# A change to a kernel

A Trainium2 kernel in raw Bass. Each change is traced through the code before it is run; then its result is given, and at the end why.

## The inputs

From the reference program:

~~~python
D_MODEL = 1024
BATCH = 1
SEQ = 512
DEPTH = 1
NSA_HEADS = 8
NSA_GROUPS = 2
HEADS_PER_GROUP = NSA_HEADS // NSA_GROUPS
HEAD_DIM = 64
NSA_WIDTH = NSA_HEADS * HEAD_DIM
KV_WIDTH = NSA_GROUPS * HEAD_DIM
CMP_BLOCK = 32
CMP_STRIDE = 16
CMP_HIDDEN = 256
SEL_BLOCK = 64
SEL_TOPK = 16
WINDOW = 512
Q_BLOCK = 64
ROPE_THETA = 10000.0
FORCED_SCORE = 1.0e4
NEG = -1.0e30
S5_WIDTH = D_MODEL // 2
S5_GROUP = 16
S5_GROUPS = S5_WIDTH // S5_GROUP
S5_STATE = 64
DT_MIN = 1.0e-3
DT_MAX = 1.0e-1
N_BRANCHES = 2
RMS_EPS = 1.0e-6
D_IN = NSA_WIDTH + 6 * KV_WIDTH + 3 * NSA_HEADS + NSA_WIDTH + 2 * S5_WIDTH + N_BRANCHES * D_MODEL
kernel_name = "hybrid_nsa_s5_gated_block"
~~~

The reference program's inputs, by name, type and shape:

~~~text
x: float32 [1, 512, 1024]
norm_g: float32 [1, 1024]
w_in: float32 [1, 1024, 4888]
cmp_pos_k: float32 [1, 32, 64]
cmp_pos_v: float32 [1, 32, 64]
cmp_w1_k: float32 [1, 2048, 256]
cmp_w2_k: float32 [1, 256, 64]
cmp_w1_v: float32 [1, 2048, 256]
cmp_w2_v: float32 [1, 256, 64]
s5_lam_re: float32 [1, 32, 64]
s5_lam_im: float32 [1, 32, 64]
s5_log_dt: float32 [1, 32]
s5_b_re: float32 [1, 32, 64, 16]
s5_b_im: float32 [1, 32, 64, 16]
s5_c_re: float32 [1, 32, 16, 64]
s5_c_im: float32 [1, 32, 16, 64]
s5_d: float32 [1, 512]
w_glu: float32 [1, 512, 512]
b_glu: float32 [1, 512]
w_proj_nsa: float32 [1, 512, 1024]
w_proj_s5: float32 [1, 512, 1024]
w_out: float32 [1, 1024, 1024]
final_g: float32 [1024]
~~~

## The kernel

This version passes the check below. Parts that the changes do not touch are left out, as marked.

~~~python
from contextlib import ExitStack
import concourse.bass as bass
from concourse import mybir
F32 = mybir.dt.float32
F32R = mybir.dt.float32r
ALU = mybir.AluOpType
ACT = mybir.ActivationFunctionType
AX_X = mybir.AxisListType.X
P = 128
T, D = 512, 1024
NT = T // P
KT = D // P
HEADS, GROUPS, DH = 8, 2, 64
HPG = HEADS // GROUPS
NC = 32
S5W = 512
SG, SC, SN = 32, 16, 64
# ... lines 18 to 21 left out
GP = SG // 2
# ... lines 23 to 28 left out
COL = dict(q=0, kc=512, vc=640, ksl=768, vsl=896, kwi=1024, vwi=1152, gl=1280, gn=1304, u=1816, gs=2328,
           mga=2840, mgb=3864)
VAL_N = 2 * P + 3 * HEADS
NRAW, NSPLIT = 3, 2
BLK = 1024
def weight_blocks():
    b = [(f"u{t}", 1) for t in range(4)] + [(f"q{t}", 1) for t in range(4)]
    b += [(n, 1) for n in ("ksl", "kwi", "kc", "vc", "val0", "val1", "val2", "gs0", "gs1")]
    b += [(n, 1) for n in ("gs2", "gs3", "gn0", "gn1", "gn2", "glu0", "gn3", "glu1")]
    for dp in range(4):
        parts = [(f"pb{dp}", 1), (f"mgb{2 * dp}", 1), (f"mgb{2 * dp + 1}", 1)]
        b += parts[1:] + parts[:1] if dp == 0 else parts
        b += [(f"pa{dp}", 1), (f"mga{2 * dp}", 1), (f"mga{2 * dp + 1}", 1)]
# ... lines 42 to 49 stand in the diff
TILE_SETS = ((3,), (0, 1), (2,))
def attention_steps():
    return [(r, b, tiles) for r in range(HPG) for b in range(2) for tiles in TILE_SETS]
def width(tiles):
    return sum(P * (i + 1) for i in tiles)
def tile_offsets(tiles):
    return [(i, width(tiles[:k])) for k, i in enumerate(tiles)]
VAL_KT = [(0, 3), (3, 6), (6, 8)]
FILL = dict(gn1=(1, 4), gn2=(7, 10), glu0=(12, 13), glu1=(15, 16), gn3=(18, 20), glu2=(22, 23), glu3=(24, 25),
            MB0=(26, 27))
FILL_BANK = dict(glu3=0, MB0=1)
def fill_pieces():
    at = {}
    for job, (s0, s1) in FILL.items():
        n = 4 if job[:3] == "glu" else KT
# ... lines 65 to 68 left out
D_TERM_AT, GELU_AT, Z_SPLIT_AT = (4, 5), (5, 6), (6, 7)
LAG = 3
def bank_plan():
    uses, reads, jobs = [0] * 8, [0] * 8, {}
    def use(job, bank, nreads=1, nfills=1):
        before = reads[bank]
# ... lines 75 to 78 left out
    def pj(job, nreads=1, banks=tuple(range(8))):
        use(job, banks[ring[0] % len(banks)], nreads)
        ring[0] += 1
    for kt in range(KT):
# ... lines 83 to 88 left out
    for r in range(2):
        use(f"CT{r}", 3 + r, 3)
# ... lines 91 to 100 left out
    for m, b in enumerate((4, 0, 1, 2)):
# ... lines 102 to 127 left out
    steps = attention_steps()
    NS = len(steps)
# ... lines 130 to 139 left out
        for job in FILL:
# ... lines 141 to 143 left out
    for dp in range(4):
        for kind in ("MB", "B", "A", "MA") if dp == 0 else ("B", "MB", "A", "MA"):
            for d in (2 * dp, 2 * dp + 1):
                if f"{kind}{d}" not in FILL:
# ... lines 148 to 155 left out
def build_program(nc, a, out):
    blocks = weight_blocks()
    block_at = {n: k for k, (n, _) in enumerate(blocks)}
    split_at, k_split = {}, 0
    for n, split in blocks:
        if split:
            split_at[n] = k_split
            k_split += 1
    split_names = [n for n, s in blocks if s]
    steps = attention_steps()
    NS = len(steps)
    pieces = fill_pieces()
    rows_before = [2 * sum(len(t) for _, _, t in steps[:s]) for s in range(NS + 1)]
    J = bank_plan()
    ctx = ExitStack()
    with ctx:
        def sb(name, shape, dt=F32):
            return ctx.enter_context(nc.sbuf_tensor(name, shape, dt))
        def shared(name, size, *sets):
            made = {}
            for tensors in sets:
                with ExitStack() as once:
                    for n, shape, dt in tensors:
                        made[n] = once.enter_context(nc.sbuf_tensor(n, shape, dt))
            sb(name, [P, size])
            return made
        hT_hi = sb("hT_hi", [P, KT, T], F32R)
        hT_lo = sb("hT_lo", [P, KT, T], F32R)
        raw = sb("raw", [P, NRAW, BLK])
        w_hi = sb("w_hi", [P, NSPLIT, BLK], F32R)
        w_lo = sb("w_lo", [P, NSPLIT, BLK], F32R)
        m = shared("room_x", 4096,
                   [("x_sb", [P, NT, D], F32)],
                   [("u_perm", [P, 4, CH, NCH], F32), ("probT", [P, 4, T], F32)],
                   [("below_w1", [P, 4, T], F32), ("w1_even", [P, 2, 4, 256], F32)],
                   [("r_sb", [P, NT, D], F32)])
        x_sb, u_perm, probT, w1_even, r_sb = (m[n] for n in ("x_sb", "u_perm", "probT", "w1_even", "r_sb"))
        qr = sb("qr", [P, HPG, T])
        m = shared("room_q", 2048, [("qn", [P, HPG, T], F32)], [("tmp", [P, 4, T], F32)])
        qn, tmp = m["qn"], m["tmp"]
        sg_nsa = tmp[:, 2:4, :]
        m = shared("room_k", 1024, [("bb", [P, 2, GP, SC], F32)], [("kr", [P, 2, T], F32)], [("gfin", [P, D], F32)])
        bb, kr, gfin = m["bb"], m["kr"], m["gfin"]
        m = shared("room_v", 1024, [("c_nat", [P, 2, 4, SN], F32)],
                   [("v_tok", [P, NT, 2, P], F32)])
# ... lines 201 to 207 stand in the diff
                   [("w1_odd", [P, 2, 4, 256], F32), ("Y_sb", [P, GP, NCH], F32)],
                   [("oT_hi", [P, 4, T], F32R), ("oT_lo", [P, 4, T], F32R)])
        W, pb_sb, k_swap, w1_odd, Y_sb, oT_hi, oT_lo = (
            m[n] for n in ("W", "pb_sb", "k_swap", "w1_odd", "Y_sb", "oT_hi", "oT_lo"))
        m = shared("room_2", 4096,
                   [("b_rows", [P, 2, P, SC], F32)],
                   [("E_re", [P, GP, CH, SC], F32), ("E_nim", [P, GP, CH, SC], F32), ("WT", [P, GP, P], F32)],
                   [("prob", [P, 4, GROUPS, T], F32)],
                   [("m_hi", [P, KT, T], F32R)])
        b_rows, E, WT, prob, m_hi = m["b_rows"], (m["E_re"], m["E_nim"]), m["WT"], m["prob"], m["m_hi"]
        m = shared("room_3", 2 * GP * (RUN + 1) * NRUN,
                   [("X", [P, 2, GP, RUN + 1, NRUN], F32)],
                   [("z_hi", [P, 4, T], F32R), ("z_lo", [P, 4, T], F32R)],
                   [("m_lo", [P, KT, T], F32R)])
        X, z_hi, z_lo, m_lo = m["X"], m["z_hi"], m["z_lo"], m["m_lo"]
        m = shared("room_4", 4096,
                   [("rows", [P, 7, P], F32), ("dt_in", [P, 2], F32)],
                   [("TT", [P, GP, CH, SC], F32), ("below_u", [P, 1024], F32), ("U_sh", [P, GP, NCH], F32)],
                   [("yT", [P, 4, T], F32)],
                   [("f_hi", [P, 4, T], F32R), ("f_lo", [P, 4, T], F32R)])
        par_rows, dt_in = m["rows"], m["dt_in"]
        TT, U_sh, yT, f_hi, f_lo = (m[n] for n in ("TT", "U_sh", "yT", "f_hi", "f_lo"))
        m = shared("room_t", 2048, [("rope", [P, 3, T], F32)], [("z", [P, 4, T], F32)])
        rope, z = m["rope"], m["z"]
        m = shared("room_m", 2048, [("q_swap", [P, HPG, T], F32)], [("sg_s5", [P, 4, T], F32)])
        q_swap, sg_s5 = m["q_swap"], m["sg_s5"]
        m = shared("room_5", 640, [("KR", [P, GP, SC], F32), ("shift", [P, CH - 1, P], F32)],
                   [("hidn", [GROUPS * NC, 2, 256], F32)])
        KR, shift, hidn = m["KR"], m["shift"], m["hidn"]
        m = shared("room_6", 512, [("CS", [P, SG, SC], F32)], [("v_blk", [P, GROUPS, HPG * DH], F32)])
# ... lines 238 to 244 stand in the diff
        d_col, bias_glu = pcol[:, 80:84], pcol[:, 84:88]
        powers_sb = sb("powers", [P, 2 * (CH + RUN + RUN2) * GP])
        pwt = sb("pwt", [P, 2, 2, CH, GP])
        hid = sb("hid", [P, 2, 2, GROUPS * NC])
        w2 = sb("w2", [P, 2, 2, DH])
        kcT = sb("kcT", [P, GROUPS, NC])
        cmask = sb("cmask", [P, 2, NT, NC])
        gate = sb("gate", [P, NT, HEADS, 3])
        nmax_c = sb("nmax_c", [P, NT, HEADS])
        den_c = sb("den_c", [P, NT, HEADS])
        coef_c = sb("coef_c", [P, NT, HEADS])
        nmax = sb("nmax", [P, 4, GROUPS, 2])
        den = sb("den", [P, 4, GROUPS, 2])
        coef = sb("coef", [P, 4, GROUPS, 2])
        g_in = sb("g_in", [P, KT])
        half_bias = sb("half_bias", [P, 4])
        rms = sb("rms", [P, 6, NT])
        ssq4 = sb("ssq4", [P, NT, 4])
# ... lines 263 to 265 left out
        for n, count in (("pw", CH), ("pq", RUN), ("ps", RUN2)):
            first = sum(2 * c * GP for _, c in table_at.values())
# ... lines 268 to 274 left out
        def sem(name):
            return ctx.enter_context(nc.semaphore(name))
        filled = [sem(f"bank{i}_filled") for i in range(8)]
        drained = [sem(f"bank{i}_drained") for i in range(8)]
        x_in = [sem(f"x{i}_in") for i in range(NT)]
        ident_in, consts_in, rows_in, dt_row_in, dt_spread, b_in, c_in, cmp_in, x_again, gfin_in, g_in_loaded = (sem(n) for n in (
            "ident_in", "consts_in", "rows_in", "dt_row_in", "dt_spread", "b_in", "c_in", "cmp_in", "x_again", "gfin_in", "g_in_loaded"))
        raw_full = [sem(f"raw{i}_full") for i in range(NRAW)]
        hi_done, lo_done, part_used = (sem(n) for n in ("w_hi_done", "w_lo_done", "w_part_used"))
        xs3_done = sem("x3_scaled")
        ssq_done, var_done, sqrt_done, xs_done, hhi_done = (sem(n) for n in (
            "ssq_done", "variance_done", "sqrt_done", "x_scaled", "hT_hi_done"))
        dve, act = sem("dve_chain"), sem("act_chain")
        s5_dt, s5_arg, s5_act, bb_built, w_first, w_built, e_built = (sem(n) for n in (
            "s5_dt", "s5_arguments", "s5_functions", "bb_built", "W_first_lag", "W_built", "E_built"))
        u_out, u_in, scan_done, y_out, y_in, yd_done, z_done, z_split = (sem(n) for n in (
            "u_scratch_out", "U_in", "scan_done", "y_scratch_out", "y_in", "y_with_D", "z_done",
            "z_split"))
# ... lines 293 to 300 stand in the diff
        y_ready = [sem(f"out{i}_low_ready") for i in range(NT)]
        y_high_ready = [sem(f"out{i}_high_ready") for i in range(NT)]
        zhi_done, fhi_done = sem("z_hi_done"), sem("f_hi_done")
        kc_zero = sem("kcT_zeroed")
        w1_in, compressed = [sem("w1_even_in"), sem("w1_odd_in")], sem("compressed")
        ohi_done = sem("oT_hi_done")
        inv_done = sem("inverse_root_done")
        u_scr = nc.dram_tensor("u_scratch", (S5W, CH, NCH), F32, kind="Internal").ap()
        y_scr = nc.dram_tensor("y_scratch", (S5W, CH, NCH), F32, kind="Internal").ap()
        w4 = W[:, :, :, :].rearrange("p (q r) e c -> p r q e c", r=2)
        def bk(job):
            return bank[J[job][0]]
        def open_bank(eng, job):
            b, before, _, _ = J[job]
# ... lines 315 to 318 left out
        def wait_fill(eng, job):
            b, _, fills, _ = J[job]
            eng.wait_ge(filled[b], fills)
        def drain(ins, job):
            ins.then_inc(drained[J[job][0]], 1)
        def wait_copied(eng, job):
            b, before, _, _ = J[job]
            eng.wait_ge(drained[b], before + 1)
        def wait_drained(eng, job):
            b, _, _, reads = J[job]
            eng.wait_ge(drained[b], reads)
        def last_job(name):
            base = name.rstrip("0123456789")
            n = name[len(base):]
            if base == "glu":
                return f"glu{2 * int(n) + 1}"
# ... lines 335 to 347 left out
        part_at = {n: k + 1 for k, n in enumerate(n for n, _ in blocks if last_job(n) is None)}
# ... lines 349 to 354 left out
        for k, (n, _) in enumerate(blocks):
# ... lines 356 to 381 left out
        def view(buf, s, dims):
            return buf[:, s, 0:dims[0] * dims[1]].rearrange("p (k n) -> p k n", n=dims[1])
        def wdims(name):
            return block_source(name)[1]
        def split_views(name):
            dims = wdims(name)
            if name == "wo3_1":
                return [f[:, 0:2, :].rearrange("p a t -> p (a t)").rearrange("p (k n) -> p k n", n=dims[1]) for f in (f_hi, f_lo)]
            return [view(w, slot(name), dims) for w in (w_hi, w_lo)]
# ... lines 391 to 393 left out
        def _(sp):
# ... lines 395 to 400 left out
            def u_from_scratch():
                sp.wait_ge(u_out, 64)
                by_pos = u_scr.rearrange("(q r c) s k -> r s c q k", r=2, c=SC)
                for par in range(2):
                    for e in range(CH):
                        row = SN * par + SC * e
                        sp.dma_start(U_sh[row:row + SC], by_pos[par, CH - 1 - e]).then_inc(u_in, 16)
            def y_through_scratch():
# ... lines 409 to 411 left out
                for par in range(2):
                    for j in range(CH):
                        for h in range(2):
                            row = SN * (par if h == 0 else 1 - par) + SC * j
                            gps = slice(GP // 2 * h, GP // 2 * h + GP // 2)
                            sp.dma_start(by_pos[par, j][:, gps], Y_sb[row:row + SC, gps]).then_inc(y_out, 16)
# ... lines 418 to 450 left out
            for k, (name, split) in enumerate(blocks):
# ... lines 452 to 455 left out
                if k >= NRAW:
                    before, was_split = blocks[k - NRAW]
                    if was_split:
                        sp.wait_ge(lo_done, split_at[before] + 1)
                    else:
                        wait_used(sp, before)
                src, dims = block_source(name)
                dst, full = view(raw, k % NRAW, dims), raw_full[k % NRAW]
# ... lines 464 to 466 left out
                elif name[:2] == "gn" or name[0] == "q":
                    c = COL[name[:-1]] + DH * int(name[-1])
                    w = a["w_in"][0].rearrange("(kt p) n -> p kt n", p=P)
                    for g in range(GROUPS):
                        sp.dma_start(dst[:, :, DH * g:DH * g + DH],
                                     w[:, :, c + HPG * DH * g:c + HPG * DH * g + DH]).then_inc(full, 16)
                elif name[:2] == "pa":
                    c = 256 * int(name[2])
                    for g in range(GROUPS):
                        w = a["w_proj_nsa"][0, HPG * DH * g:HPG * DH * g + HPG * DH, c:c + 256]
# ... lines 477 to 481 left out
                if name in ("ksl", "vc", "gs3", "gn0"):
                    compression_weights(("ksl", "vc", "gs3", "gn0").index(name))
                if name == "q3":
                    u_from_scratch()
                if name == "gn3":
                    y_through_scratch()
                if name == "pb1":
                    sp.wait_ge(oT_split, 4)
# ... lines 490 to 496 left out
            sp.wait_ge(stored, 2 * 16 * NT)
        @block.gpsimd
        def _(pl):
            pl.wait_ge(dt_row_in, 16)
            nc.gpsimd.tensor_copy(par_rows[0:GP, 2, :].rearrange("p (r n) -> p r n", r=2),
                                  dt_in[0:GP, :].unsqueeze(2).broadcast_to((GP, 2, SN))).then_inc(dt_spread, 1)
            nc.gpsimd.memset(flat_k[:, :, :, NC - 1:NC], 0.0).then_inc(flat_zero, 1)
            nc.gpsimd.memset(kcT[:, :, :], 0.0).then_inc(kc_zero, 1)
            nc.gpsimd.memset(flat_v[:, :, :, NC - 1:NC], 0.0).then_inc(flat_zero, 1)
            def low_part(lo, whole, hi, tiles, ready, signal):
                for t in tiles:
# ... lines 508 to 532 stand in the diff
            ac.dma_start(g_in[:, :], a["norm_g"][0].rearrange("(k p) -> p k", p=P)).then_inc(g_in_loaded, 16)
            def split_hi(j):
                name = split_names[j]
                dims, k = wdims(name), block_at[name]
                ac.wait_ge(raw_full[k % NRAW], raw_count[name])
                if name == "wo3_1":
                    wait_fill(ac, "B7")
                elif j >= NSPLIT:
                    wait_used(ac, split_names[j - NSPLIT])
                nc.scalar.activation(split_views(name)[0], view(raw, k % NRAW, dims), ACT.Copy)\
                    .then_inc(hi_done, 1)
            def after(name):
                if split_at[name] + NSPLIT < len(split_names):
                    split_hi(split_at[name] + NSPLIT)
            def evacuate(job, dst, src, func=ACT.Copy, **kw):
                wait_fill(ac, job)
                drain(nc.scalar.activation(dst, src, func, **kw), job)
            ac.wait_ge(ident_in, 16)
            nc.scalar.activation(rms[:, 5, 0:2], ident[:, 0:2], ACT.Sqrt)
            def square(i):
                ac.wait_ge(x_in[i], 16)
                junk = (qr, qn)[i // 2][:, 2 * (i % 2):2 * (i % 2) + 2, :].rearrange("p a b -> p (a b)")
                nc.scalar.activation(junk, x_sb[:, i, :], ACT.Square, accum_out=rms[:, 0, i:i + 1]).then_inc(ssq_done, 1)
            def root(m):
                two = slice(2 * m, 2 * m + 2)
                ac.wait_ge(var_done, m + 1)
# ... lines 559 to 565 left out
            ac.wait_ge(inv_done, 2)
            nc.scalar.activation(x_sb[:, 3, :], x_sb[:, 3, :], ACT.Copy, scale=rms[:, 3, 3:4]).then_inc(xs3_done, 1)
            ac.wait_ge(g_in_loaded, 16)
            for kt in range(KT):
                wait_fill(ac, f"xT{kt}")
# ... lines 571 to 573 left out
            wait_drained(ac, "PAR")
            nc.scalar.activation(s5p[:, 0, :], pcol[:, 2 * GP:3 * GP], ACT.Exp).then_inc(s5_dt, 1)
            ac.wait_ge(s5_arg, 1)
# ... lines 577 to 579 left out
            for t in range(4):
                evacuate(f"u{t}", u_perm[:, t].rearrange("p s (j m) -> p s j m", m=NRUN),
                         bk(f"u{t}")[:, :].rearrange("p (m j s) -> p s j m", s=CH, j=RUN))
                after(f"u{t}")
            ac.wait_ge(bb_built, 2)
# ... lines 585 to 592 left out
            def copy_out(job, swap, scale):
                wait_fill(ac, job)
# ... lines 595 to 614 left out
            ac.wait_ge(consts_in, 16 * 4)
            ac.wait_ge(w_built, 8)
# ... lines 617 to 632 left out
            for k in range(2):
                evacuate(f"TT{k}", TT[:, :, 2 * k:2 * k + 2, :].rearrange("p g j c -> p j g c"),
                         bk(f"TT{k}")[:, :].rearrange("p (j g c) -> p j g c", j=2, c=SC))
# ... lines 636 to 638 left out
            for i in range(NT):
                if i == NT - 1:
                    after("val2")
                evacuate(f"V{i}", v_tok[:, i].rearrange("p b c -> p (b c)"), bk(f"V{i}")[:, 0:2 * P])
                evacuate(f"V{i}", gate[:, i].rearrange("p h b -> p (h b)"), bk(f"V{i}")[:, 2 * P:VAL_N], ACT.Tanh, scale=0.5)
            ac.wait_ge(kr_done, 2)
            def gate_s5(t):
                evacuate(f"gs{t}", sg_s5[:, t, :], bk(f"gs{t}")[:, :], ACT.Silu)
# ... lines 647 to 649 left out
            for r, n in enumerate(("HK", "HV")):
                evacuate("H", hidn[:, r, :], bk("H")[SN * r:SN * r + SN, 0:256], ACT.Gelu_apprx_tanh)
            evacuate("HT", hid[:, :, :, :].rearrange("p r h n -> p (r h n)"), bk("HT")[:, 0:256])
            ac.wait_ge(kc_zero, 1)
            for g in range(GROUPS):
                rows = slice(DH * g, DH * g + DH)
                evacuate("KCMP", kcT[rows, g, :], bk("KCMP")[rows, 0:NC])
            for t in (2, 3):
                gate_s5(t)
            def cmp_exp(m):
                ac.wait_ge(cs_done, m + 1)
                e = e_cmp[:, 2 * m:2 * m + 2]
                nc.scalar.activation(e, e, ACT.Exp, scale=-1.0).then_inc(ce_done, 1)
            def copy_y(m):
                gp = GP // 2 * (m % 2) + m // 2 * 2
                evacuate(f"Y{m}", Y_sb[:, gp:gp + 2, :].rearrange("p a b -> p (a b)"), bk(f"Y{m}")[:, 0:2 * NCH])
            for m in range(4):
                copy_y(m)
            cmp_exp(0)
            for m in range(4, 8):
                copy_y(m)
            cmp_exp(1)
            for g in range(GROUPS):
                evacuate(f"PET{g}", peT[:, g].rearrange("p i q -> p (i q)"), bk(f"PET{g}")[:, :])
            tanh_user = [None]
            def tanh_free(user):
                if tanh_user[0]:
                    wait_drained(ac, tanh_user[0])
                tanh_user[0] = user
            def fill_part(job):
                kind, t = job[:-1], int(job[-1])
                wait_fill(ac, job)
                tanh_free(job)
                bias = half_bias[:, t:t + 1] if kind == "glu" else 0.0
                nc.scalar.activation(tmp[:, 0, :], bk(job)[:, :], ACT.Tanh, scale=0.5, bias=bias).then_inc(th_done, 1)
                if kind != "glu":
# ... lines 686 to 702 stand in the diff
                        for k, (i, c) in enumerate(tile_offsets(steps[s][2])):
                            pi = prob[:, s % 4, g, c:c + P * (i + 1)]
                            nc.scalar.activation(pi, pi, ACT.Exp, scale=-1.0, bias=nmax[:, s % 4, g, k:k + 1],
                                                 accum_out=den[:, s % 4, g, k:k + 1]).then_inc(e_done, 1)
                if s in GELU_AT:
                    for t in two_tiles(s, GELU_AT):
                        ac.wait_ge(yd_done, t + 1)
                        nc.scalar.activation(z[:, t, :].rearrange("p (m j s) -> p s j m", s=CH, j=RUN),
                                             yT[:, t, :].rearrange("p (s j m) -> p s j m", j=RUN, m=NRUN),
                                             ACT.Gelu_apprx_tanh).then_inc(z_done, 1)
                if s in pieces and s == FILL[pieces[s][0]][1] and pieces[s][0] != "MB0":
                    fill_part(pieces[s][0])
            for dp in range(4):
                for kind, user in (("MB", "B"), ("MA", "A")):
                    for d in (2 * dp, 2 * dp + 1):
# ... lines 718 to 720 left out
                        wait_fill(ac, f"{kind}{d}")
# ... lines 722 to 724 left out
                        drain(nc.scalar.activation(tmp[:, 0, :], bk(f"{kind}{d}")[:, :], ACT.Tanh, scale=0.5), f"{kind}{d}")
                        if not gate_first:
                            after(f"mg{user.lower()}{d}")
                        elif d % 2:
                            after("pb0")
            nc.scalar.activation(rms[:, 5, 2:4], ident[:, 0:2], ACT.Sqrt)
# ... lines 731 to 735 left out
            for i in range(NT):
                ac.wait_ge(r_done, i + 1)
# ... lines 738 to 740 left out
            for i in range(NT):
                ac.wait_ge(r_done, NT + 1 + i // 2)
                square(1, i, slice(512, 768))
            for i in range(NT):
                ac.wait_ge(r_done, NT + 3 + i)
                square(2, i, slice(768, 1024))
                ac.wait_ge(fin_var, i + 1)
                nc.scalar.activation(rms[:, 2, i:i + 1], rms[:, 1, i:i + 1], ACT.Sqrt).then_inc(fin_sqrt, 1)
                ac.wait_ge(root_done, i + 1)
# ... lines 750 to 752 left out
        def _(pe):
            def mm3(dst, w, x, first, last):
                nc.tensor.matmul(dst, w[0], x[1], start=first, stop=False, skip_group_check=True)
                nc.tensor.matmul(dst, w[1], x[0], start=False, stop=False, skip_group_check=True)
                return nc.tensor.matmul(dst, w[0], x[0], start=False, stop=last, skip_group_check=True)
            def weights(name):
                pe.wait_ge(lo_done, split_at[name] + 1)
# ... lines 760 to 786 left out
            for i in range(NT):
                if i < 3:
                    pe.wait_ge(xs_done, i + 1)
# ... lines 790 to 834 left out
            for g in range(SG):
                gp, par = g // 2, g % 2
                ins = nc.tensor.matmul(bk("KR")[SN * par:SN * par + SN, SC * gp:SC * gp + SC],
                                       W[:, g].rearrange("p e c -> p (e c)"), CS[:, g, :], start=True, stop=True,
                                       skip_group_check=True)
# ... lines 840 to 867 left out
            for k in range(2):
                open_bank(pe, f"TT{k}")
                for jj in range(2):
                    j = 2 * k + jj
                    down = shift[:, j, :] if j < CH - 1 else ident[:, :]
                    ins = nc.tensor.matmul(bk(f"TT{k}")[:, 256 * jj:256 * jj + 256], down,
                                           KR[:, :, :].rearrange("p g c -> p (g c)"), start=True, stop=True,
                                           skip_group_check=True)
# ... lines 876 to 928 left out
            for half in range(2):
                for g in range(GROUPS):
                    ins = nc.tensor.matmul(bk("KCMP")[DH * g:DH * g + DH, 0:NC], w2[:, 0, half, :],
                                           hid[:, 0, half, NC * g:NC * g + NC], start=(half == 0), stop=(half == 1),
                                           skip_group_check=True)
# ... lines 934 to 946 left out
            for m in range(2):
                open_bank(pe, f"SCC{m}")
                for ii in range(2):
                    i = 2 * m + ii
                    for r in range(HPG):
                        c = (ii * HPG + r) * GROUPS * NC
                        ins = nc.tensor.matmul(bk(f"SCC{m}")[:, c:c + GROUPS * NC], qn[:, r, P * i:P * i + P],
                                               kcT[:, :, :].rearrange("p g c -> p (g c)"), start=True, stop=True,
                                               skip_group_check=True)
# ... lines 956 to 960 left out
            pe.wait_ge(e_built, 4)
            for n in range(4):
                for h in range(2):
                    open_bank(pe, f"Y{2 * n + h}")
                for k in range(2):
                    quads = []
                    for h in range(2):
                        for par in range(2):
                            to = SN * (par if h == 0 else 1 - par)
                            quads.append((h, par, GP // 2 * h + 2 * n + k, slice(SN * par, SN * par + SN),
                                          bk(f"Y{2 * n + h}")[to:to + SN, NCH * k:NCH * k + NCH]))
                    for h, par, gp, rows, dst in quads:
                        nc.tensor.matmul(dst, TT[rows, gp].rearrange("p j c -> p (j c)"), U_sh[rows, gp, :],
                                         start=True, stop=False, skip_group_check=True)
                    for ri in range(2):
                        for h, par, gp, rows, dst in quads:
                            ins = nc.tensor.matmul(dst, E[ri][rows, gp].rearrange("p j c -> p (j c)"),
                                                   X[rows, ri, gp, 0:RUN, :].rearrange("p j m -> p (j m)"), start=False, stop=(ri == 1),
                                                   skip_group_check=True)
# ... lines 980 to 982 left out
            pe.wait_ge(cm_done, 1)
            for g in range(GROUPS):
                four_transposes(f"PET{g}", [e_cmp[:, i, HPG * g:HPG * g + HPG, :].rearrange("p h c -> p (h c)")
                                            for i in range(NT)])
            wait_drained(pe, "VCMP")
            def scores(s):
                r, b, tiles = steps[s]
                for g in range(GROUPS):
                    open_bank(pe, f"S{g}_{s}")
                for i, c in tile_offsets(tiles):
                    n = P * (i + 1)
                    for g in range(GROUPS):
                        rows = slice(DH * g, DH * g + DH)
                        ins = nc.tensor.matmul(bk(f"S{g}_{s}")[:, c:c + n], qr[rows, r, P * i:P * i + P],
                                               kr[rows, b, 0:n], start=True, stop=True, skip_group_check=True)
                        if i == tiles[-1]:
                            fill(ins, f"S{g}_{s}")
            def blocks_of(tiles):
                return [(kt, [(i, c) for i, c in tile_offsets(tiles) if i >= kt]) for kt in range(tiles[-1] + 1)]
            def transposes(w):
# ... lines 1003 to 1015 stand in the diff
                r, b, tiles = steps[w]
                o = bk(f"O{r}")
                if w % 6 == 0:
                    open_bank(pe, f"O{r}")
                    for g in range(GROUPS):
                        wait_drained(pe, f"PET{g}")
                        nc.tensor.matmul(o[DH * g:DH * g + DH, :], v_blk[:, g, DH * r:DH * r + DH],
                                         peT[:, g].rearrange("p i q -> p (i q)"), start=True, stop=False, skip_group_check=True)
                for g in range(GROUPS):
                    wait_drained(pe, f"PT{g}_{w}")
                col = 0
                for kt, at in blocks_of(tiles):
                    n = P * len(at)
                    for g in range(GROUPS):
                        ins = nc.tensor.matmul(o[DH * g:DH * g + DH, P * at[0][0]:P * at[0][0] + n],
                                               v_tok[:, kt, b, DH * g:DH * g + DH], probT[:, 2 * (w % 2) + g, col:col + n],
                                               start=False, stop=(kt == tiles[-1]), skip_group_check=True)
                        if kt == tiles[-1]:
                            ins.then_inc(pv_done, 1)
                    col += n
            pe.wait_ge(qr_done, HPG)
# ... lines 1037 to 1039 left out
            for s in range(NS + LAG + 1):
                w = s - LAG
                if s < NS:
                    scores(s)
                if 0 <= w < NS:
                    transposes(w)
                if s in pieces:
                    job, k0, k1 = pieces[s]
# ... lines 1048 to 1050 left out
                    elif kind == "glu":
                        pe.wait_ge(z_split, 4)
                        half_block(job, f"glu{t // 2}", (z_hi, z_lo), P * (t % 2), (k0, k1))
# ... lines 1054 to 1057 left out
            for dp in range(4):
                if dp == 0:
                    channel_major("MB1", "mgb1")
                pe.wait_ge(f_split, 4)
                for d in (2 * dp, 2 * dp + 1):
                    half_block(f"B{d}", f"pb{dp}", (f_hi, f_lo), P * (d % 2))
# ... lines 1064 to 1066 left out
                pe.wait_ge(oT_split, 4)
# ... lines 1068 to 1110 left out
        def _(ve):
            V = nc.vector
            chain = [0]
            def link(ins):
                chain[0] += 1
                ins.then_inc(dve, 1)
                ve.wait_ge(dve, chain[0])
# ... lines 1118 to 1135 left out
            for m in range(2):
# ... lines 1137 to 1139 left out
                for i in (0, 1) if m == 0 else (2,):
                    V.tensor_scalar(x_sb[:, i, :], x_sb[:, i, :], rms[:, 3, i:i + 1], None, MUL).then_inc(xs_done, 1)
            ve.wait_ge(g_in_loaded, 16)
            for kt in range(KT):
                ve.wait_ge(hhi_done, kt + 1)
                drain(V.scalar_tensor_tensor(out=hT_lo[:, kt, :], in0=bk(f"xT{kt}")[:, :], scalar=g_in[:, kt:kt + 1],
                                             in1=hT_hi[:, kt, :].bitcast(F32), op0=MUL, op1=SUB), f"xT{kt}")
            wait_fill(ve, "PAR")
            drain(V.tensor_copy(pcol[:, :], bk("PAR")[:, 0:88]), "PAR")
# ... lines 1149 to 1184 left out
            for o, (z0, z1), op in ((bb[:, 0], (ZRE, ZIM), SUB), (bb[:, 1], (ZIM, ZRE), ADD)):
                drain(V.tensor_tensor(ta, b_re, per_channel(z0), MUL), "B")
                ins = V.tensor_tensor(tb, b_im, per_channel(z1), MUL)
                drain(ins, "B")
# ... lines 1189 to 1205 left out
            def products(table, n, re, im, cross, qs):
                shape = (P, GP // 2, n, SC)
                size = GP // 2 * n * SC
                pr, pi = (table[:, r, 0:n, qs].rearrange("p k q -> p q k").unsqueeze(3).broadcast_to(shape) for r in range(2))
# ... lines 1210 to 1215 left out
            for r in range(2):
                wait_fill(ve, f"CT{r}")
                sign = (1.0, -1.0)[r]
                cv = bk(f"CT{r}")[0:SN, :]
                drain(V.tensor_scalar(CS[SN * r:SN * r + SN].rearrange("p g c -> p (g c)"), cv, sign, None, MUL), f"CT{r}")
                cv = cv.rearrange("p (q r c) -> p r q c", r=2, c=SC)
                for par in range(2):
                    drain(V.tensor_scalar(CT[SN * par:SN * par + SN, r], cv[:, par], sign, None, MUL), f"CT{r}")
# ... lines 1224 to 1231 left out
            def build_e(cross, h):
                pa, pb = products(pw_sb, CH, CT[:, 0], CT[:, 1], cross, halves[h])
                V.tensor_tensor(E[int(cross)][:, halves[h]], pa, pb, SUB if cross else ADD).then_inc(e_built, 1)
                ve.wait_ge(e_built, 2 * int(cross) + h + 1)
            ve.wait_ge(consts_in, 16 * 4)
            def rotate(n, job, dst, swap, sine, cos, done, count):
# ... lines 1238 to 1242 left out
                drain(V.tensor_tensor(dst, bk(job)[:, :], cos, MUL), job)
                wait_drained(ve, job)
                V.tensor_tensor(dst, dst, sx_a[:, :], ADD).then_inc(done, 1)
                ve.wait_ge(done, count)
# ... lines 1247 to 1250 left out
            def flatten(r):
                job, flat = (("kc", flat_k), ("vc", flat_v))[r]
                wait_fill(ve, job)
                for jp in range(2):
                    to = slice(DH * jp, DH * jp + DH)
                    for g in range(GROUPS):
                        src = bk(job)[DH * g:DH * g + DH, :].rearrange("p (n k j) -> p j k n", k=8, j=2)
                        for kh in range(2):
                            ins = V.tensor_tensor(flat[to, 8 * kh:8 * kh + 8, g, 0:NC - 1], src[:, jp, :, kh:kh + NC - 1],
                                                  pos[to, r, 8 * kh:8 * kh + 8].unsqueeze(2).broadcast_to((DH, 8, NC - 1)),
                                                  ADD)
                            drain(ins, job)
# ... lines 1263 to 1288 left out
            def carry_in(dst, src, power, shape, done=None):
# ... lines 1290 to 1292 left out
                for r, (s0, s1), op in ((0, (src[0], src[1]), SUB), (1, (src[1], src[0]), ADD)):
# ... lines 1294 to 1297 left out
                    if r and done is not None:
                        last.then_inc(done, 1)
# ... lines 1300 to 1333 left out
            V.tensor_scalar(gate[:, :, :, :], gate[:, :, :, :], 1.0, None, ADD).then_inc(gate_done, 1)
            ve.wait_ge(vz_done, 1)
            wait_fill(ve, "VCMP")
            for r in range(HPG):
                rows = slice(NC * r, NC * r + NC)
                drain(V.tensor_copy(v_blk[rows, :, DH * r:DH * r + DH],
                                    bk("VCMP")[rows, 0:GROUPS * DH].rearrange("p (g d) -> p g d", g=GROUPS)), "VCMP")
            wait_fill(ve, "H")
            for m in range(2):
                job = f"SCC{m}"
                wait_fill(ve, job)
                for ii in range(2):
                    i = 2 * m + ii
                    src = bk(job)[:, 256 * ii:256 * ii + 256].rearrange("p (r g c) -> p g r c", g=GROUPS, c=NC)
                    drain(V.tensor_tensor(e_cmp[:, i].rearrange("p (g r) c -> p g r c", g=GROUPS), src,
                                          cmask[:, 1, i].unsqueeze(1).unsqueeze(1).broadcast_to((P, GROUPS, HPG, NC)), ADD), job)
                wait_drained(ve, job)
                tiles = slice(2 * m, 2 * m + 2)
                e, low = e_cmp[:, tiles], nmax_c[:, tiles]
                link(V.tensor_reduce(low, e, AX_X, ALU.min))
                V.tensor_tensor(e, e, low.unsqueeze(3).broadcast_to((P, 2, HEADS, NC)), SUB).then_inc(cs_done, 1)
            for m in range(2):
                tiles = slice(2 * m, 2 * m + 2)
                e = e_cmp[:, tiles]
                ve.wait_ge(ce_done, m + 1)
                tt(e, e, cmask[:, 0, tiles].unsqueeze(2).broadcast_to((P, 2, HEADS, NC)), MUL)
                link(V.tensor_reduce(den_c[:, tiles], e, AX_X, ALU.add))
            ve.wait_ge(gate_done, 1)
            ts(den_c[:, :, :], den_c[:, :, :], 1.0e-30, None, ALU.max)
            link(V.reciprocal(coef_c[:, :, :], den_c[:, :, :]))
            tt(coef_c[:, :, :], coef_c[:, :, :], gate[:, :, :, 0], MUL)
            V.tensor_tensor(e_cmp[:, :, :, :], e_cmp[:, :, :, :],
                            coef_c[:, :, :].unsqueeze(3).broadcast_to((P, NT, HEADS, NC)), MUL).then_inc(cm_done, 1)
            def fill_part(n, job):
                kind, t = job[:-1], int(job[-1])
                ve.wait_ge(th_done, n + 1)
                if job == "glu0":
                    ve.wait_ge(z_split, 4)
                if kind == "glu":
                    drain(V.scalar_tensor_tensor(out=z[:, t, :], in0=tmp[:, 0, :], scalar=1.0, in1=z[:, t, :],
# ... lines 1374 to 1377 left out
                    V.tensor_copy(f_hi[:, t, :], z[:, t, :]).then_inc(fhi_done, 1)
                else:
                    drain(V.scalar_tensor_tensor(out=sg_nsa[:, t % 2, :], in0=tmp[:, 0, :], scalar=1.0, in1=bk(job)[:, :],
                                                 op0=ADD, op1=MUL), job)
            def gate_pair(c):
                job = f"O{c}"
                ve.wait_ge(pv_done, 12 * (c + 1))
                wait_drained(ve, f"gn{c}")
                if c > 0:
                    ve.wait_ge(oT_split, c)
                drain(V.tensor_tensor(tmp[:, 1, :], bk(job)[:, :], sg_nsa[:, c % 2, :], MUL), job)
                wait_drained(ve, job)
                V.tensor_copy(oT_hi[:, c, :], tmp[:, 1, :]).then_inc(ohi_done, 1)
            for m in range(8):
                wait_fill(ve, f"Y{m}")
            ve.wait_ge(kr_done, 2)
            fill_part(0, "gn0")
            fills = 1
            def masked(s, g):
                job = f"S{g}_{s}"
                wait_fill(ve, job)
                for k, (i, c) in enumerate(tile_offsets(steps[s][2])):
# ... lines 1400 to 1425 stand in the diff
                    fill_part(fills, pieces[s - 1][0])
                    fills += 1
# ... lines 1428 to 1437 stand in the diff
                        V.scalar_tensor_tensor(out=yT[:, t, :], in0=u_perm[:, t].rearrange("p s k -> p (s k)"),
                                               scalar=d_col[:, t:t + 1], in1=yT[:, t, :], op0=MUL, op1=ADD)\
                         .then_inc(yd_done, 1)
                if s in Z_SPLIT_AT:
                    for t in two_tiles(s, Z_SPLIT_AT):
                        ve.wait_ge(z_done, t + 1)
                        V.tensor_copy(z_hi[:, t, :], z[:, t, :]).then_inc(zhi_done, 1)
            gate_pair(HEADS // 2 - 1)
            ve.wait_ge(oT_split, HEADS // 2)
            for dp in range(4):
                for d in (2 * dp, 2 * dp + 1):
                    wait_drained(ve, f"MB{d}")
                    wait_fill(ve, f"B{d}")
                    drain(V.scalar_tensor_tensor(out=tmp[:, 1 + d % 2, :], in0=tmp[:, 0, :], scalar=1.0,
                                                 in1=bk(f"B{d}")[:, :], op0=ADD, op1=MUL), f"B{d}")
                for d in (2 * dp, 2 * dp + 1):
                    wait_drained(ve, f"MA{d}")
                    wait_fill(ve, f"A{d}")
                    drain(V.scalar_tensor_tensor(out=tmp[:, 3, :], in0=tmp[:, 0, :], scalar=1.0,
# ... lines 1457 to 1459 left out
                    tt(tmp[:, 3, :], tmp[:, 3, :], tmp[:, 1 + d % 2, :], ADD)
                    link(V.tensor_copy(m_hi[:, d, :], tmp[:, 3, :]))
                    V.tensor_tensor(m_lo[:, d, :], tmp[:, 3, :], m_hi[:, d, :].bitcast(F32), SUB).then_inc(m_split, 1)
# ... lines 1463 to 1465 left out
            def residual(job, tiles, cols):
                wait_fill(ve, job)
                n, width = tiles.stop - tiles.start, cols.stop - cols.start
                r2 = r_sb[:, tiles, cols]
                V.scalar_tensor_tensor(out=r2, in0=bk(job)[:, 0:n * width].rearrange("p (i c) -> p i c", i=n), scalar=0.125,
                                       in1=r2, op0=MUL, op1=ADD).then_inc(r_done, 1)
            def times_gain(tiles, cols):
                r = r_sb[:, tiles, cols]
                n, width = tiles.stop - tiles.start, cols.stop - cols.start
                V.tensor_tensor(r, r, gfin[:, cols].unsqueeze(1).broadcast_to((P, n, width)), MUL).then_inc(rg_done, 1)
# ... lines 1476 to 1484 left out
            for i in range(NT):
                residual(f"W3_{i}", slice(i, i + 1), slice(768, 1024))
                ve.wait_ge(fin_sq, 2 * NT + i + 1)
                link(V.tensor_reduce(rms[:, 0, i:i + 1], ssq4[:, i:i + 1, 0:3], AX_X, ALU.add))
# ... lines 1489 to 1531 left out
~~~

## The check

Each version is built for the chip and then run in the instruction-level simulator with its race detector on. The run must end, and the outputs must be finite and agree with the reference within bounds. A version can fail by a data race, a semaphore race, a deadlock, NaN or inf, wrong values, a read of memory that it has not written, or a refusal by the build. The simulator fills memory that was never written with NaN and refuses most reads of bytes that still belong to an earlier tile.

## Change 1, to the kernel above

~~~diff
--- before.py
+++ after.py
@@ -42,8 +42,6 @@
     b += [(f"wa{n}", 1) for n in range(4)]
     b += [(f"wo{q}_{h}", 1) for q in (2, 3) for h in range(2)]
     return b
-F_LOW_AFTER = ["gn3", "glu1", "mgb0", "mgb1"]
-O_LOW_AFTER = ["gn3", "glu1", "mgb0", "pb0"]
 def two_tiles(step, steps):
     k = steps.index(step)
     return 2 * k, 2 * k + 1
@@ -201,7 +199,9 @@
         c_nat, v_tok = m["c_nat"], m["v_tok"]
         m = shared("room_flat", 2048,
                    [("flat_k", [P, 16, GROUPS, NC], F32), ("flat_v", [P, 16, GROUPS, NC], F32)],
-                   [("peT", [P, GROUPS, NT, P], F32), ("e_cmp", [P, NT, HEADS, NC], F32)])
+                   [("peT", [P, GROUPS, NT, P], F32), ("e_cmp", [P, NT, HEADS, NC], F32)],
+                   [("below_diag", [P, GROUPS, NT, P], F32), ("diag_a", [P, GROUPS, 2, P], F32), ("diag_b", [P, GROUPS, 2, P], F32)])
+        diag = [m["diag_a"], m["diag_b"]]
         flat_k, flat_v, peT, e_cmp = (m[n] for n in ("flat_k", "flat_v", "peT", "e_cmp"))
         m = shared("room_1", 4096,
                    [("W", [P, SG, CH, SC], F32), ("pb_sb", [P, 512], F32), ("k_swap", [P, 2, T], F32)],
@@ -238,7 +238,9 @@
         CS, v_blk = m["CS"], m["v_blk"]
         causal = sb("causal", [P, T])
         ident = sb("ident", [P, P])
-        CT = sb("CT", [P, 2, GP, SC])
+        m = shared("room_c", 512, [("CT", [P, 2, GP, SC], F32)], [("diag_c", [P, GROUPS, 2, P], F32)])
+        CT = m["CT"]
+        diag.append(m["diag_c"])
         s5p = sb("s5p", [P, 15, GP])
         pcol = sb("pcol", [P, 88])
         pos = pcol[:, 48:80].rearrange("p (r k) -> p r k", r=2)
@@ -293,8 +295,8 @@
         halves_swapped, sin_set = sem("halves_swapped"), sem("sine_in_psum")
         qr_done, kr_done, gate_done, flat_zero, vz_done = (sem(n) for n in (
             "q_roped", "k_roped", "gates_done", "flat_zeroed", "v_blk_zeroed"))
-        cs_done, ce_done, cm_done, e_done, p_done, pv_done = (sem(n) for n in (
-            "cmp_shifted", "cmp_exp", "cmp_masked", "exp_done", "prob_done", "pv_done"))
+        cs_done, ce_done, cm_done, e_done, coef_done, diag_done, pv_done = (sem(n) for n in (
+            "cmp_shifted", "cmp_exp", "cmp_masked", "exp_done", "coef_done", "diagonals_done", "pv_done"))
         bias_done, th_done, f_split, oT_split, m_split, r_done, fin_sq, fin_var, fin_sqrt, rg_done, root_done, stored = (sem(n) for n in (
             "half_bias_done", "tanh_done", "f_split", "oT_split", "merged_split", "residual_done", "final_squares", "final_variance",
             "final_sqrt", "times_gain", "final_root", "stored"))
@@ -508,25 +510,58 @@
                     pl.wait_ge(ready, t + 1)
                     nc.gpsimd.tensor_tensor(lo[:, t, :], whole[:, t, :], hi[:, t, :].bitcast(F32),
                                             ALU.subtract).then_inc(signal, 1)
-            for j, name in enumerate(split_names):
-                if j == 0:
-                    pl.wait_ge(xs_done, NT - 1)
+            def weights_low(name):
+                j = split_at[name]
                 pl.wait_ge(hi_done, j + 1)
-                hi, lo = split_views(name)
-                nc.gpsimd.tensor_tensor(lo, view(raw, block_at[name] % NRAW, wdims(name)), hi.bitcast(F32),
+                dims, k = wdims(name), block_at[name]
+                w = view(raw, k % NRAW, dims)
+                nc.gpsimd.tensor_tensor(view(w_lo, j % NSPLIT, dims), w, view(w_hi, j % NSPLIT, dims).bitcast(F32),
                                         ALU.subtract).then_inc(lo_done, 1)
-                if name == "glu0":
-                    low_part(z_lo, z, z_hi, range(4), zhi_done, z_split)
-                if name in O_LOW_AFTER:
-                    c = O_LOW_AFTER.index(name)
-                    pl.wait_ge(ohi_done, c + 1)
-                    nc.gpsimd.tensor_tensor(oT_lo[:, c, :], tmp[:, 1, :], oT_hi[:, c, :].bitcast(F32),
-                                            ALU.subtract).then_inc(oT_split, 1)
-                if name in F_LOW_AFTER:
-                    low_part(f_lo, z, f_hi, [F_LOW_AFTER.index(name)], fhi_done, f_split)
+            def heads_low(c):
+                pl.wait_ge(ohi_done, c + 1)
+                nc.gpsimd.tensor_tensor(oT_lo[:, c, :], tmp[:, 1, :], oT_hi[:, c, :].bitcast(F32),
+                                        ALU.subtract).then_inc(oT_split, 1)
+            def diagonals(w):
+                r, b, tiles = steps[w]
+                if w >= 3:
+                    wait_fill(pl, f"PT1_{w - 3}")
+                pl.wait_ge(coef_done, w + 1)
+                for g in range(GROUPS):
+                    for k, i in enumerate(tiles):
+                        nc.gpsimd.tensor_scalar(diag[w % 3][:, g, k, :], ident[:, :], coef[:, w % 4, g, k:k + 1],
+                                                gate[:, i, HPG * g + r, 1 + b:2 + b], ALU.mult, ALU.mult).then_inc(diag_done, 1)
+            pl.wait_ge(xs_done, NT - 1)
+            first_in_attention = split_at["gn2"]
+            for name in split_names[:first_in_attention]:
+                weights_low(name)
                 if name == "val0":
                     wait_fill(pl, "KR")
                     nc.gpsimd.memset(v_blk[:, :, :], 0.0).then_inc(vz_done, 1)
+            done = first_in_attention
+            wait_fill(pl, "PET1")
+            pl.wait_ge(e_built, 4)
+            pl.wait_ge(gate_done, 1)
+            for s in range(NS + LAG + 1):
+                if 1 <= s <= NS:
+                    diagonals(s - 1)
+                if s == 0:
+                    weights_low("gn2")
+                    done += 1
+                if s - 1 in pieces and s - 1 == FILL[pieces[s - 1][0]][1]:
+                    job = pieces[s - 1][0]
+                    if job[:2] == "gn" or job in ("glu1", "glu3"):
+                        weights_low(split_names[done])
+                        done += 1
+                if s - 1 in Z_SPLIT_AT:
+                    low_part(z_lo, z, z_hi, two_tiles(s - 1, Z_SPLIT_AT), zhi_done, z_split)
+                for t in range(4):
+                    if s - 2 == FILL[f"glu{t}"][1]:
+                        low_part(f_lo, z, f_hi, [t], fhi_done, f_split)
+                if s >= 11 and s % 6 == 5:
+                    heads_low((s - 11) // 6)
+            heads_low(HEADS // 2 - 1)
+            for name in split_names[done:]:
+                weights_low(name)
         @block.scalar
         def _(ac):
             ac.dma_start(ident[:, :], a["ident"]).then_inc(ident_in, 16)
@@ -686,17 +721,9 @@
                     after(job)
                 elif t % 2:
                     after(f"glu{t // 2}")
-            def copy_probs(w):
-                n = width(steps[w][2])
-                if w >= 2:
-                    ac.wait_ge(pv_done, 2 * (w - 1))
-                evacuate(f"PT1_{w}", probT[:, 2 * (w % 2) + 1, 0:n], bk(f"PT1_{w}")[:, 0:n])
             ac.wait_ge(bias_done, 1)
             fill_part("gn0")
             for s in range(NS + LAG + 1):
-                w = s - LAG
-                if 0 <= w < NS:
-                    copy_probs(w)
                 if s < NS:
                     for g in range(GROUPS):
                         wait_drained(ac, f"S{g}_{s}")
@@ -1003,13 +1030,13 @@
                 tiles = steps[w][2]
                 for g in range(GROUPS):
                     job = f"PT{g}_{w}"
-                    pe.wait_ge(p_done, rows_before[w] + len(tiles) * (g + 1))
+                    pe.wait_ge(diag_done, rows_before[w] + len(tiles) * (g + 1))
                     open_bank(pe, job)
                     col = 0
                     for kt, at in blocks_of(tiles):
                         for i, c in at:
-                            ins = nc.tensor.transpose(bk(job)[:, col:col + P], prob[:, w % 4, g, c + P * kt:c + P * kt + P],
-                                                      ident[:, :])
+                            ins = nc.tensor.matmul(bk(job)[:, col:col + P], prob[:, w % 4, g, c + P * kt:c + P * kt + P],
+                                                   diag[w % 3][:, g, tiles.index(i), :], start=True, stop=True, skip_group_check=True)
                             col += P
                     fill(ins, job)
             def weighted_values(w):
@@ -1400,26 +1427,20 @@
                     n = P * (i + 1)
                     drain(V.tensor_tensor_reduce(prob[:, s % 4, g, c:c + n], bk(job)[:, c:c + n], causal[:, T - n:T], 1.0,
                                                  3.0e38, ADD, ALU.min, nmax[:, s % 4, g, k:k + 1]), job)
-            def copy_probs(w):
+            def copy_probs(w, g):
                 n = width(steps[w][2])
-                wait_fill(ve, f"PT0_{w}")
+                wait_fill(ve, f"PT{g}_{w}")
                 if w >= 2:
                     ve.wait_ge(pv_done, 2 * (w - 1))
-                drain(V.tensor_copy(probT[:, 2 * (w % 2), 0:n], bk(f"PT0_{w}")[:, 0:n]), f"PT0_{w}")
-            def normalise(s):
-                r, b, tiles = steps[s]
+                drain(V.tensor_copy(probT[:, 2 * (w % 2) + g, 0:n], bk(f"PT{g}_{w}")[:, 0:n]), f"PT{g}_{w}")
+            def coefficients(s):
                 ve.wait_ge(e_done, rows_before[s + 1])
-                n = len(tiles)
-                link(V.reciprocal(coef[:, s % 4, :, 0:n], den[:, s % 4, :, 0:n]))
-                for g in range(GROUPS):
-                    for k, (i, c) in enumerate(tile_offsets(tiles)):
-                        pi = prob[:, s % 4, g, c:c + P * (i + 1)]
-                        V.tensor_scalar(pi, pi, coef[:, s % 4, g, k:k + 1], gate[:, i, HPG * g + r, 1 + b:2 + b], MUL, MUL)\
-                         .then_inc(p_done, 1)
+                n = len(steps[s][2])
+                V.reciprocal(coef[:, s % 4, :, 0:n], den[:, s % 4, :, 0:n]).then_inc(coef_done, 1)
             for s in range(NS + LAG + 1):
                 w = s - LAG
                 if 0 <= w < NS:
-                    copy_probs(w)
+                    copy_probs(w, 0)
                 if s >= 10 and s % 6 == 4:
                     gate_pair((s - 10) // 6)
                 if s - 1 in pieces and s - 1 == FILL[pieces[s - 1][0]][1] and pieces[s - 1][0] != "MB0":
@@ -1428,10 +1449,13 @@
                 if s < NS:
                     if s >= 4:
                         wait_fill(ve, f"PT1_{s - 4}")
-                    for g in range(GROUPS):
-                        masked(s, g)
+                    masked(s, 0)
                 if 1 <= s <= NS:
-                    normalise(s - 1)
+                    coefficients(s - 1)
+                if 0 <= w < NS:
+                    copy_probs(w, 1)
+                if s < NS:
+                    masked(s, 1)
                 if s in D_TERM_AT:
                     ve.wait_ge(y_in, 16)
                     for t in two_tiles(s, D_TERM_AT):
~~~

### Trace

1. The hunks, in the diff's order.
 - `F_LOW_AFTER` and `O_LOW_AFTER` go.
 - `room_flat` gains a third set, with `diag_a` and `diag_b` behind `below_diag`.
 - `CT` moves into `room_c`, and `diag_c` shares its bytes.
 - Semaphore `p_done` is replaced by `coef_done` and `diag_done`.
 - Pool: one loop over `split_names` becomes `weights_low`, `heads_low`, `diagonals` and a step loop. They touch `w_hi`, `w_lo`, `raw`, `oT_lo`, `f_lo`, `z_lo`, `diag`, `lo_done`, `oT_split`, `f_split`, `z_split` and `diag_done`.
 - ACT: `copy_probs` goes, so `PT1_w` is no longer drained there.
 - PE: the transposes become matmuls against `diag[w % 3]` and wait on `diag_done`.
 - DVE: `copy_probs(w, g)` covers both groups, `normalise` becomes `coefficients`, and the two `masked` calls are separated.

2. Does `diag` fit the rooms without touching live bytes? `below_diag` is 2*4*128 = 1024 elements, equal to `peT`. `diag_a` and `diag_b` take 512 each, so offsets 1024 to 2047 lie on `e_cmp` (4*8*32 = 1024). `peT`, which PE still reads when `w % 6 == 0`, is not touched. The last printed reader of `e_cmp` is the PET1 transposition; `wait_fill(pl, "PET1")` closes it. `CT` is 2*16*16 = 512 and `diag_c` is 2*2*128 = 512. `build_e` reads `CT` and ends in `e_built`, and Pool waits for 4. There is no growth in SBUF.

3. Are the operands of `nc.gpsimd.tensor_scalar` legal and written? `ident`, `coef` and `gate` lie in SBUF, and both scalars are [P, 1] F32. `gate` is final at `gate_done` 1, which Pool waits for. `coef` comes from `V.reciprocal(...).then_inc(coef_done, 1)`, against `pl.wait_ge(coef_done, w + 1)`. No Pool operand is in PSUM. Each Q7 core reads only its own partitions.

4. Does the ring of three diagonals hold? `diagonals(3)` overwrites `diag[0]` after `wait_fill(pl, "PT1_0")`, the last matmul that reads it. `diagonals(23)` waits for PT1_20. The counts also fit: step 0 has tiles (3,), so PE waits for 1 and 2. Step 1 has (0, 1) and `rows_before[1]` = 2, so PE waits for 4 and 6. Pool increments once per tile and group in the same order.

5. Are `coef`, `den` and `prob` reused too soon? `coefficients(4)` runs in DVE step 5 after `wait_fill(ve, "PT1_1")`. That fill needs `diagonals(1)`, which is later than `diagonals(0)`. The last one, `coefficients(23)` in step 24, follows the wait on PT0_21. `prob[:, s % 4]` is rewritten after the PT1_{s-4} fill. ACT rewrites `den` at step s, each group after its own S job is drained, and DVE has passed `coefficients(s-4)`, the last reader of that slot, by then. These close.

6. Does the matmul give the same transposition? With prob as the stationary operand, out = prob.T @ diag, so column q is scaled by its coefficient times its gate. Each 128-column write has `start=True` and is never accumulated onto, so clearing the bank's bits loses nothing. The exponentials reach PE through `e_done`, `coef_done` and `diag_done`.

7. Can the queues lock? In DVE step s, `copy_probs(s-3, 1)` waits for PT1_{s-3}, which PE makes in its step s after `scores(s)`, from a Pool iteration s-2. `heads_low(0)` in Pool step 11 needs `gate_pair(0)` in DVE step 10. That needs PT0_7, whose diagonals are in Pool step 8. The calls at 11, 17, 23 and after the loop match DVE steps 10, 16, 22 and the tail. z low is at steps 7 and 8, before PE's `glu0` at 12. f low is at 15, 18, 24 and 27, each one step after DVE's copy. No cycle appears in the printed lines; the bank plan is left out.

8. Are the weight low parts still in ACT's order? `split_at["gn2"]` is 21. Pool handles gn2 at step 0, glu0 at 5 (ACT's `after("gn1")` at step 4), gn3 at 11 (ACT 10), glu1 at 17 (ACT 16), mgb0 at 21 (ACT 20) and mgb1 at 26 (ACT 25). pb0 and the rest follow the loop. PE's uses at 12, 18, 22 and 26 come later. The order closes.

9. Does `weights_low` use the same buffers as the old loop? The old lines were `hi, lo = split_views(name)`, and `split_views` has a special case: `if name == "wo3_1"` it returns views of `(f_hi, f_lo)`. The new line is always `view(w_lo, j % NSPLIT, dims)` less nothing special, with `view(w_hi, j % NSPLIT, dims)` as the high part. ACT's `split_hi` is unchanged and still writes `split_views(name)[0]`, so the high part of `wo3_1` goes into `f_hi`. The last split names are wo2_0, wo2_1, wo3_0, wo3_1. With `NSPLIT` = 2, `wo3_1` has the same index modulo 2 as `wo2_1`. Pool therefore reads the high part of `wo2_1` and overwrites that block's low part in `w_lo`.

10. Does anything make that overwrite wait for PE's use of `wo2_1`? Normally `split_hi` has `wait_used(ac, split_names[j - NSPLIT])`, and Pool inherits it through `hi_done`. For `wo3_1` that branch is replaced by `wait_fill(ac, "B7")`, a job that precedes the output projection. The raw load waits for the block three earlier, wo2_0, through `lo_done`, which is Pool's own count and says nothing of PE's use of `wo2_1`. The split of wo3_0 waits for use of wo2_0 only. So after wo2_0 is used, ACT may finish both high copies and Pool may write `w_lo` while PE's matmuls with wo2_1 still read it. The exact place of ACT's last `after` call is in lines left out, but `after` itself carries no wait for PE.

11. What else follows? The low part of `wo3_1` is never written into `f_lo`. `weights`, whose return is left out, would take it from `split_views` if it is like the rest, and would find the low part of f there. Those values are finite, so that alone would be wrong values. If the overwrite beats PE, wo2_1's low part is wrong too.

12. The attention pipeline closes at its riskiest new access, `diag` over `e_cmp`, through the PET1 fill. The first fault met is Pool's write to `w_lo` for `wo3_1`, against PE's reads of `wo2_1` in the same slot, with no semaphore between them. The wrong low part of `wo3_1` is certain but shows only in the final values, possibly within the bounds. The forecast is a data race, with wrong values second.

Verdict before the run: it fails with a data race (chance of passing: 5 in 100).

### Result

The version failed with a data race.

~~~text
RaceCondition: Single-core race (core 0)
WRITE(w_lo) without proper synchronization with prior op READ(w_lo) which is PE instruction #2128, but this WRITE is only synchronized with PE instructions through #2091.
Prior Instruction I-3724 :  PE Matmult out=[dt.float32@bank6_set+256:[[512, 128], [1, 256]]] in=[dt.float32r@w_lo_set:[[2048, 128], [1, 256]], dt.float32r@m_hi_set+2432:[[4096, 128], [1, 128]]] start_tensor_calc=False stop_tensor_calc=False tile_size=(128, 128) tile_position=(0, 0) 
Current Instruction I-533 :  PL TensorTensor wait:S[w_hi_done]>=57 out=[dt.float32r@w_lo_set:[[2048, 128], [1, 1024]]] in=[dt.float32@raw_set+2048:[[3072, 128], [1, 1024]], dt.float32@w_hi_set:[[2048, 128], [1, 1024]]] op=AluOpType.subtract  update:S[w_lo_done]++1
~~~

## Trying a fix

Steps 9 and 10 found this fault. The message's WRITE is Pool instruction I-533, after w_hi_done 57, into w_lo; the READ is PE #2128, while Pool is synchronized with PE only through #2091. The repair must restore split_views in weights_low, for both parts.

~~~diff
--- before.py
+++ after.py
@@ -514,7 +514,6 @@
                 j = split_at[name]
                 pl.wait_ge(hi_done, j + 1)
-                dims, k = wdims(name), block_at[name]
-                w = view(raw, k % NRAW, dims)
-                nc.gpsimd.tensor_tensor(view(w_lo, j % NSPLIT, dims), w, view(w_hi, j % NSPLIT, dims).bitcast(F32),
+                hi, lo = split_views(name)
+                nc.gpsimd.tensor_tensor(lo, view(raw, block_at[name] % NRAW, wdims(name)), hi.bitcast(F32),
                                         ALU.subtract).then_inc(lo_done, 1)
             def heads_low(c):
~~~

With both views from split_views, the low part of wo3_1 goes to f_lo, behind the same B7 wait on ACT that already guards f_hi, and w_lo keeps the low part of wo2_1 for PE. No count or space changes. The remaining risk is a second fault that this race hid, in the reordered Pool queue or the diagonals; steps 4, 5, 7 and 8 found those closed in the printed lines. Chance of passing: 86 in 100.

The patched version passed the check.

The pass confirms that the reported race is gone and shows no second fault; the patched version was not run on a chip. The patch cures the fault: both parts of `wo3_1` again come from `split_views`. It adds no wait and gives up nothing of the change. The pass tests the diagonals, the new Pool order and this hunk together. The forecast's "closed in the printed lines" left step 7's bank plan unseen.

## Why change 1 failed

The rule comes from `split_views`: an exception made for one name binds every engine that touches that block. For `wo3_1` ACT's `split_hi` drops the wait on PE for the slot, so Pool may not write the slot for `wo3_1` without a wait of its own for PE's use of `wo2_1`. Before the change, `hi, lo = split_views(name)` kept Pool out of it.

A chip would be harmed. The Trainium skill's architecture page says engines run in parallel and synchronise only through semaphores, so Pool could replace `w_lo` under PE.

The trace in hindsight. The forecast was right. Steps 9 and 10 decided it: the lost special case, then the missing wait on PE.

Step 7 is false where it puts f low at "15, 18, 24 and 27". `s - 2 == FILL[f"glu{t}"][1]` with ends 13, 16, 23 and 25 gives 15, 18, 25 and 27; 24 is DVE's copy for glu2.

Step 7 left the bank plan unseen, and step 11 guessed the return of `weights`. The patched version, which keeps the new pipeline, settles the deadlock doubt for the simulator. It also lacks step 11's second fault.

To carry over. When a loop body is rewritten as a helper and a lookup such as `split_views` is replaced by inline addressing, check every special name the lookup handles and which wait the other engine drops for that name.
